# A change to a kernel

A Trainium2 kernel in Tile. Each change is traced through the code before it is run; then its result is given, and at the end why.

## The inputs

From the reference program:

~~~python
D_MODEL = 1024
BATCH = 1
SEQ = 1024
DEPTH = 2
N_META = 16
Q_BLOCK = 128
ROPE_THETA = 10000.0
EPS = 1e-6
MLA_NOPE_DIM = 128
MLA_ROPE_DIM = 64
MLA_V_DIM = 128
MLA_QK_DIM = MLA_NOPE_DIM + MLA_ROPE_DIM
MLA_HEADS = (D_MODEL // 2) // MLA_V_DIM
MLA_Q_RANK = D_MODEL // 4
MLA_KV_RANK = D_MODEL // 8
DIFF_HEAD_DIM = 64
DIFF_V_DIM = 2 * DIFF_HEAD_DIM
DIFF_HEADS = (D_MODEL // 2) // DIFF_V_DIM
MLA_OUT = MLA_HEADS * MLA_V_DIM
DIFF_OUT = DIFF_HEADS * DIFF_V_DIM
MIX_WIDTH = MLA_OUT + DIFF_OUT
IN_SIZES = (MLA_Q_RANK, MLA_KV_RANK, MLA_ROPE_DIM,
            DIFF_HEADS * 2 * DIFF_HEAD_DIM, DIFF_HEADS * 2 * DIFF_HEAD_DIM, DIFF_OUT)
IN_WIDTH = sum(IN_SIZES)
D_FF = -(-8 * D_MODEL // (3 * 256)) * 256
kernel_name = 'hymba_mla_diffattn_swiglu'
_drawn_inputs = setup_inputs
def setup_inputs(seed: int = 0) -> dict:
    key = jax.random.key(seed)
    ks = jax.random.split(key, 24)
    f32 = jnp.float32
    def w(k, shape, fan_in):
        return jax.random.normal(k, shape, f32) * (fan_in ** -0.5)
    def gain(k, shape):
        return 1.0 + 0.02 * jax.random.normal(k, shape, f32)
    return {
        'x': jax.random.normal(ks[0], (BATCH, SEQ, D_MODEL), f32),
        'meta_tokens': jax.random.normal(ks[1], (N_META, D_MODEL), f32),
        'attn_norm': gain(ks[2], (DEPTH, D_MODEL)),
        'w_in': w(ks[3], (DEPTH, D_MODEL, IN_WIDTH), D_MODEL),
        'mla_q_a_norm': gain(ks[4], (DEPTH, MLA_Q_RANK)),
        'w_q_up': w(ks[5], (DEPTH, MLA_Q_RANK, MLA_HEADS * MLA_QK_DIM), MLA_Q_RANK),
        'mla_kv_a_norm': gain(ks[6], (DEPTH, MLA_KV_RANK)),
        'w_kv_up': w(ks[7], (DEPTH, MLA_KV_RANK, MLA_HEADS * (MLA_NOPE_DIM + MLA_V_DIM)), MLA_KV_RANK),
        'mla_q_norm': gain(ks[8], (DEPTH, MLA_QK_DIM)),
        'mla_k_norm': gain(ks[9], (DEPTH, MLA_QK_DIM)),
        'diff_q_norm': gain(ks[10], (DEPTH, DIFF_HEAD_DIM)),
        'diff_k_norm': gain(ks[11], (DEPTH, DIFF_HEAD_DIM)),
        'lambda_q1': 0.1 * jax.random.normal(ks[12], (DEPTH, DIFF_HEAD_DIM), f32),
        'lambda_k1': 0.1 * jax.random.normal(ks[13], (DEPTH, DIFF_HEAD_DIM), f32),
        'lambda_q2': 0.1 * jax.random.normal(ks[14], (DEPTH, DIFF_HEAD_DIM), f32),
        'lambda_k2': 0.1 * jax.random.normal(ks[15], (DEPTH, DIFF_HEAD_DIM), f32),
        'diff_subln': gain(ks[16], (DEPTH, DIFF_V_DIM)),
        'w_o': w(ks[17], (DEPTH, MIX_WIDTH, D_MODEL), MIX_WIDTH),
        'ffn_norm': gain(ks[18], (DEPTH, D_MODEL)),
        'w_gate_up': w(ks[19], (DEPTH, D_MODEL, 2 * D_FF), D_MODEL),
        'w_down': w(ks[20], (DEPTH, D_FF, D_MODEL), D_FF),
    }
def setup_inputs(seed=0):
    import zlib
    import numpy as np
    out = dict(_drawn_inputs(seed))
    spreads = {}
    factors = {'mla_q_a_norm': 8.0,
     'mla_kv_a_norm': 8.0,
     'mla_q_norm': 8.0,
     'mla_k_norm': 8.0,
     'diff_q_norm': 3.907,
     'diff_k_norm': 4.256,
     'diff_subln': 3.709,
     'ffn_norm': 3.155}
    for name, (base, spread) in spreads.items():
        noise = np.random.default_rng([zlib.crc32(name.encode()), seed]).standard_normal(out[name].shape)
        drawn = base * np.exp(spread * noise) if base else spread * noise
        out[name] = __import__('jax').numpy.asarray(drawn.astype(out[name].dtype))
    for name, factor in factors.items():
        out[name] = (out[name] * factor).astype(out[name].dtype)
    return out
~~~

## The kernel

This version passes the check below. Parts that the changes do not touch are left out, as marked.

~~~python
import math
from contextlib import ExitStack
import concourse.bass as bass
import concourse.tile as tile
from concourse import mybir
from concourse._compat import with_exitstack
F32 = mybir.dt.float32
F32R = mybir.dt.float32r
BF16 = mybir.dt.bfloat16
I32 = mybir.dt.int32
AF = mybir.ActivationFunctionType
ALU = mybir.AluOpType
AX = mybir.AxisListType
PSUM = bass.MemoryType.PSUM
P = 128
D = 1024
NC = D // P
DEPTH = 2
SEQ = 1024
NMETA = 16
T = SEQ + NMETA
# ... lines 22 to 24 left out
HD = 64
NOPE = 128
QRANK = 256
KVRANK = 128
# ... lines 29 to 39 left out
WB = 7
CHAIN = -1000
RAWB = 3
# ... lines 43 to 55 left out
DRB = 4
# ... lines 57 to 64 left out
LATE = 3000
# ... lines 66 to 156 left out
class PoolW:
    def __init__(self, rec, cm, name, bufs):
        self.rec, self.cm, self.name, self.bufs = rec, cm, name, bufs
# ... lines 160 to 164 left out
    def tile(self, shape, dtype, tag=None, name=None, bufs=None):
        return self.rec.tile(self.pool, self.name, self.bufs, shape, dtype, tag=tag, name=name, bufs=bufs)
class Recorder:
# ... lines 168 to 173 left out
        self.ops, self.tiles, self.bias = [], {}, 0
# ... lines 175 to 178 left out
    def engine(self, eng):
        rec = self
# ... lines 181 to 184 left out
    def tile(self, pool, pname, pbufs, shape, dtype, tag=None, name=None, bufs=None):
        kw = {"name": name}
        if tag is not None:
            kw["tag"] = tag
        if bufs is not None:
            kw["bufs"] = bufs
        t = pool.tile(shape, dtype, **kw)
        key = (pname, tag or name)
        self.tiles[t.tensor.name] = {"key": key, "bufs": bufs or pbufs, "acc": [], "seq": None, "psum": bass.MemoryType.PSUM in str(t.space).upper()}
        return t
# ... lines 195 to 239 left out
    def cost(eng, name, outs, ins, kw):
# ... lines 241 to 254 left out
        if eng == "scalar":
# ... lines 256 to 258 left out
            c += 93 * sum(1 for k in ("bias", "scale") if hasattr(kw.get(k), "ap"))
# ... lines 260 to 262 left out
        if eng == "vector":
# ... lines 264 to 268 left out
            ptr = sum(1 for a in ins[1:] if name.startswith(("tensor_scalar", "scalar_tensor")) and a.shape[-1] == 1)
            return 62 + (0.52 if fast else 1.04) * n + 68 * min(ptr, 1), 150
        if eng == "gpsimd":
# ... lines 272 to 275 left out
            if name == "tensor_scalar":
                return 150 + 0.84 * n + (93 if ins[1:] and ins[1].shape[-1] == 1 else 0), 150
# ... lines 278 to 280 left out
    def transfer(args, kw):
        o = kw["out"] if "out" in kw else args[0]
        b = 1
        for s in o.shape:
            b *= s
        return b * 4 / (360.0 if o.shape[-1] >= 128 else 180.0 if o.shape[-1] >= 64 else 90.0 if o.shape[-1] >= 32 else 9.0)
    def plan(self, bias):
# ... lines 288 to 290 left out
        for nm, t in self.tiles.items():
            if t.get("all"):
                if t["seq"] is None:
                    by_tag.setdefault(t["key"], []).append(nm)
                else:
                    held[t["key"]] = held.get(t["key"], 0) + 1
        seq = {nm: k for q in by_tag.values() for k, nm in enumerate(q)}
# ... lines 298 to 301 left out
        prio = [o.prio + bias.get(o.cls, 0) for o in ops]
# ... lines 303 to 306 left out
        free, port = dict(self.free), dict(self.port)
        dma_free, load = self.dma_free, self.load
        order, got = [], set()
        def try_alloc(i):
            for nm in ops[i].allocs:
# ... lines 312 to 319 left out
                ready[i] = max(ready[i], st["free"].pop(0))
# ... lines 321 to 333 left out
        for i, o in enumerate(ops):
# ... lines 335 to 337 left out
        while done < len(ops):
# ... lines 339 to 371 left out
            order.append((t, o, end, lat0))
# ... lines 373 to 381 left out
            for nm, n in o.names:
                u = users.get(nm)
                if u:
                    u[1] = max(u[1], end + lat0)
                    u[0] -= n
                    if u[0] == 0:
                        k = self.tiles[nm]["key"]
                        if k in state:
                            state[k]["free"].append(u[1])
                            kick(k)
        return max(free.values()), order, (free, port, dma_free, load)
    def flush(self):
        for o in self.ops:
            for p in o.preds.values():
                p.succ.append(o)
            two = {"tensor", "scalar"} <= {p.eng for p in o.preds.values()}
            o.pre = {"vector": 100 if two else 25, "scalar": 40, "gpsimd": 15, "tensor": 40 if o.name == "transpose" else 0}.get(o.eng, 0)
# ... lines 399 to 418 left out
def trunk_kernel(ctx: ExitStack, tc: tile.TileContext, x, meta_tokens, attn_norm, w_in, qa_norm, w_q_up,
                 kva_norm, w_kv_up, mq_norm, mk_norm, dq_norm, dk_norm, lq1, lk1, lq2, lk2, subln, w_o,
                 ffn_norm, w_gu, w_down, rope, out):
    nc = tc.nc
    rec = Recorder(nc, lambda a: isinstance(a, bass.AP))
    A, V, G, PE = rec.engine("scalar"), rec.engine("vector"), rec.engine("gpsimd"), rec.engine("tensor")
    dma = rec.engine("sync").dma_start
    def pool(name, bufs=1, space=None, side=None):
# ... lines 427 to 431 left out
        return PoolW(rec, tc.tile_pool(name=name, bufs=bufs, **kw), name, bufs)
# ... lines 433 to 436 left out
    G.affine_select(out=maskf, in_=maskf, pattern=[[-1, P]], compare_op=ALU.not_equal, fill=1.0,
                    base=0, channel_multiplier=1)
    identr = const.tile([P, P], F32R, name="ident")
    G.tensor_copy(identr, maskf)
    ident = r32(identr)
# ... lines 442 to 444 left out
    G.affine_select(out=maskf, in_=maskf, pattern=[[-1, P]], compare_op=ALU.is_ge, fill=NEG,
                    base=0, channel_multiplier=1)
    maskb = const.tile([P, P], BF16, name="maskb")
    G.tensor_copy(maskb, maskf)
    ones = const.tile([P, 2], F32, name="ones")
    G.memset(ones, 1.0)
    def col(name, src, n):
        t = const.tile([P, n], F32, name=name)
        dma(out=t, in_=src.rearrange("(c p) -> p c", p=P))
        return t
    def acopy(o, i, scale=None):
        if scale is None:
            A.activation(o, i, AF.Copy)
        else:
            A.activation(o, i, AF.Copy, scale=scale)
    def split(hi, lo, src, scale=None, eng=A):
        if eng is G:
            G.tensor_scalar(hi, src, scale, 1.0, ALU.mult, ALU.mult)
        else:
            acopy(hi, src, scale)
        if scale is None:
            V.tensor_sub(lo, src, r32(hi))
        else:
            V.scalar_tensor_tensor(lo, src, scale, r32(hi), ALU.mult, ALU.subtract)
    def rsqrt(pl, y, m, n, eng=None, tag="rs"):
        eng = eng or V
        t = pl.tile([P, n], F32, tag=tag + "t", name=tag + "t")[:m.shape[0]]
# ... lines 472 to 482 left out
    def rsqrt_exp(pl, y, m, n, eng, tag="rs"):
        t = pl.tile([P, n], F32, tag=tag + "t", name=tag + "t")[:m.shape[0]]
        A.activation(t, m, AF.Ln)
        A.activation(y, t, AF.Exp, scale=-0.5)
# ... lines 487 to 490 left out
    def mm3(*sums):
        n = len(sums[0][1])
        for k in range(n):
            for ps, terms in sums:
                ah, al, bh, bl = terms[k]
                PE.matmul(ps, lhsT=ah, rhs=bh, start=k == 0, stop=False)
                PE.matmul(ps, lhsT=ah, rhs=bl, start=False, stop=False)
                PE.matmul(ps, lhsT=al, rhs=bh, start=False, stop=k == n - 1)
    def mm3_high(ps, terms):
        n = len(terms)
        for k, (ah, al, bh, bl) in enumerate(terms):
            PE.matmul(ps, lhsT=ah, rhs=bh, start=k == 0, stop=False)
            PE.matmul(ps, lhsT=al, rhs=bh, start=False, stop=False)
        for k, (ah, al, bh, bl) in enumerate(terms):
            PE.matmul(ps, lhsT=ah, rhs=bl, start=False, stop=k == n - 1)
    def mm_meta(ps, mt, w, cols):
        wh, wl = w
        for c in range(NC):
            for k in ((0, 1) if c < NC - 1 else (1, 0)):
                if k == 0:
                    PE.matmul(ps[0:48, cols], lhsT=mt[:, c], rhs=wh[c][:, cols], start=c == 0, stop=c == NC - 1)
                else:
                    PE.matmul(ps[0:NMETA, cols], lhsT=mt[:, c, 0:NMETA], rhs=wl[c][:, cols], start=False, stop=False)
    def meta_sum(o, ps, cols):
        if cols.start:
            G.memset(o[:NMETA, 0:cols.start], 0.0)
# ... lines 517 to 541 stand in the diff
    fc2 = lp.tile([P, NT, 3], F32, name="fc2")
    lps = []
    for l in range(DEPTH):
        lam_init = 0.8 - 0.6 * math.exp(-0.3 * l)
        V.tensor_scalar_mul(gs["g_sub"][:, l], gs["g_sub"][:, l], 1.0 - lam_init)
        rh = lp.tile([P, NT], F32, name=f"rh{l}")
        rh2 = lp.tile([P, NT], F32, name=f"rh2{l}")
        ssh = lp.tile([P, NT], F32, name=f"ssh{l}")
        ssc = lp.tile([P, NT, 3], F32, name=f"ssc{l}")
        for t in (rh, rh2, ssh, ssc):
            G.memset(t, 1.0)
# ... lines 553 to 559 stand in the diff
            V.tensor_scalar_add(nlam_all[:, l:l + 1], nlam_all[:, l:l + 1], -(0.8 - 0.6 * math.exp(-0.3 * l)))
    spill = ctx.enter_context(pool("spill", space=bass.MemoryType.DRAM))
    hsctx = ctx.enter_context(ExitStack())
    hsp = hsctx.enter_context(pool("hs0", side="left"))
    xh = hsp.tile([P, NC, T], F32R, name="hh")
    xl = hsp.tile([P, NC, T], F32R, name="hl")
    hh, hT = [xh[:, c] for c in range(NC)], [xl[:, c] for c in range(NC)]
    def first_weights(l, hd, c):
        return w_in[l, c * P:(c + 1) * P, QRANK + KVRANK + HD:QRANK + KVRANK + HD + 1536].rearrange(
            "p (i n) -> p i n", i=3)[:, :, hd * P:(hd + 1) * P]
    odp = ctx.enter_context(pool("od", bufs=4, side="right"))
    w_next, norm_next = {}, []
    def input_norm(pl, pc, tl, acc, nx):
        for t in tl:
            t0, m = tok(t)
            PE.matmul(pc[:m, t:t + 1], lhsT=acc[:, t0:t0 + m], rhs=ones[:, 0:1], start=True, stop=True)
        a_, b_ = tl[0], tl[-1] + 1
        ss, r_ = nx["ssh"], nx["rh"][:, a_:b_]
        if a_ == 0:
            V.tensor_scalar(ss[:NMETA, 0:1], pc[:NMETA, 0:1], 1.0 / D, EPS, ALU.mult, ALU.add)
        f_ = max(a_, 1)
        V.tensor_scalar(ss[:, f_:b_], pc[:, f_:b_], 1.0 / D, EPS, ALU.mult, ALU.add)
        rsqrt(pl, r_, ss[:, a_:b_], b_ - a_, tag="rn")
        V.tensor_mul(nx["rh2"][:, a_:b_], r_, r_)
    for l in range(DEPTH):
        last = l == DEPTH - 1
        g_attn, g_ffn, g_qa, g_kva, g_qk, g_sub, nlam, rh, rh2, ssh, ssc = (lps[l][k] for k in (
            "g_attn", "g_ffn", "g_qa", "g_kva", "g_qk", "g_sub", "nlam", "rh", "rh2", "ssh", "ssc"))
# ... lines 588 to 591 left out
        def rope_tables(pl, srcs, load=dma, gbias=0):
            cg = pl.tile([P, NT, 2, HD], F32, name="cg")
            sg = pl.tile([P, NT, 2, HD], F32, name="sg")
# ... lines 595 to 597 left out
            for i, src in enumerate(srcs):
                gb = pl.tile([P, 1, HD], F32, name=f"gb{i}")
                rec.bias += gbias
                dma(out=gb[:, 0, :], in_=src.partition_broadcast(P))
                rec.bias -= gbias
                V.tensor_mul(cg[:, :, i, :], cg[:, :, 1, :], gb[:, 0:1, :].to_broadcast([P, NT, HD]))
                V.tensor_mul(sg[:, :, i, :], sg[:, :, 1, :], gb[:, 0:1, :].to_broadcast([P, NT, HD]))
            return cg, sg
        def psum(cx, nm, s, x_, t, v, k_=0):
            return [cx.enter_context(pool(f"{nm}{k}{l}", bufs=n, space=PSUM)) for k, n in
                    (("psS", s), ("psX", x_), ("psT", t), ("psV", v)) + ((("psK", k_),) if k_ else ())]
        wk = {}
# ... lines 610 to 617 left out
        def scores(pi, nm, score_mms, sc, nmaps):
            c0, cn, tiles = PAIRS[pi]
            pp = wk["p"]
            probs = []
            rzs = wk["small"].tile([P, 3, 2], F32, tag="rz", name="rz", bufs=4)
            if nmaps == 2 and tiles[0] == 0:
                G.memset(rzs[:, 0], 1.0)
            for t in tiles:
                if t == 0 and last:
                    continue
                t0, rows = tok(t)
                nk = t0 + rows
# ... lines 630 to 638 left out
                zz = wk["small"].tile([P, 2, 3], F32, tag="zz", name="zz", bufs=4)
                for m in range(nmaps):
                    pm = pp.tile([P, T], F32, tag="pm", name=f"pm{nm}")
                    nb = wk["small"].tile([P, 4], F32, tag="nb", name="nb", bufs=4)
                    ex = []
                    for ti, (k0, n) in enumerate(cuts):
                        s = psS.tile([P, 512], F32, tag="s", name=f"s{nm}")
                        nn = 192 if 16 < n < 192 else n
                        mms = score_mms(m, qo, rows, k0, nn)
                        diag = k0 + n == nk
                        for i, (a_, b_) in enumerate(mms):
                            if nn == 16:
                                a_, b_ = r32(a_), r32(b_)
                            PE.matmul(s[:rows, 0:nn], lhsT=a_, rhs=b_, start=i == 0, stop=(not diag) and i == len(mms) - 1)
                        if diag:
                            PE.matmul(s[:rows, n - rows:n], lhsT=identb[:rows, :rows], rhs=maskb[:rows, :rows],
                                      start=False, stop=True)
                        V.tensor_reduce(nb[:rows, ti:ti + 1], s[:rows, 0:n], AX.X, ALU.max, negate=True)
                        ex.append((ti, k0, n, s))
                    nc_ = len(cuts)
                    if nc_ > 2:
                        V.tensor_reduce(nb[:rows, 0:1], nb[:rows, 0:nc_ - 1], AX.X, ALU.min)
                    if nc_ > 1:
                        V.scalar_tensor_tensor(nb[:rows, 3:4], nb[:rows, 0:1], nb[:rows, nc_ - 1:nc_], sc(m, t)[:rows], ALU.min, ALU.mult)
                    else:
                        V.tensor_mul(nb[:rows, 3:4], nb[:rows, 0:1], sc(m, t)[:rows])
                    for (ti, k0, n, s) in ex:
                        A.activation(pm[:rows, k0:k0 + n], s[:rows, 0:n], AF.Exp, bias=nb[:rows, 3:4],
                                     scale=sc(m, t)[:rows], accum_out=zz[:rows, m, ti:ti + 1])
                    probs.append((t, rows, qo, nk, m, pm))
                if len(cuts) > 1:
                    zs = wk["small"].tile([P, 2], F32, tag="zs", name="zs", bufs=4)
                    V.tensor_reduce(zs[:rows, 0:nmaps], zz[:rows, 0:nmaps, 0:len(cuts)], AX.X, ALU.add)
                    zs = zs[:rows, 0:nmaps]
                else:
                    zs = zz[:rows, 0:nmaps, 0]
                rz = rzs[:rows, t - tiles[0], 0:nmaps]
                V.reciprocal(rz, zs)
                if nmaps == 1:
                    pm = probs[-1][5]
                    G.tensor_scalar(pm[:rows, 0:nk], pm[:rows, 0:nk], rz, 1.0, ALU.mult, ALU.mult)
                else:
                    p0, p1 = probs[-2][5], probs[-1][5]
                    cf = wk["small"].tile([P, 1], F32, tag="cf", name="cf", bufs=2)
                    V.scalar_tensor_tensor(cf[:rows], zs[:, 0:1], nlam[:rows], rz[:, 1:2], ALU.mult, ALU.mult)
                    V.scalar_tensor_tensor(p0[:rows, 0:nk], p1[:rows, 0:nk], cf[:rows, 0:1], p0[:rows, 0:nk], ALU.mult, ALU.add)
                    probs.pop()
            return (probs, rzs) if nmaps == 2 else probs
        def values(pi, nm, probs, vt, token_major):
            c0 = PAIRS[pi][0]
            po = psV.tile([P, 512], F32, tag="v", name=f"po{nm}")
            for i, (t, rows, qo, nk, m, pm) in enumerate(probs):
                blocks = [(0, NMETA, 0)] + [(NMETA + P * b, P, b + 1) for b in range(t)]
                for g in range(0, t + 1, 4):
                    grp = blocks[g:g + 4]
                    pst = psT.tile([P, 512], F32, tag="t", name=f"pt{nm}")
                    ph = wk["pt"].tile([P, 512], F32, tag="ph", name=f"ph{nm}")
                    w = min(nk, P)
                    for gi, (k0, kn, vi) in enumerate(grp):
                        PE.transpose(pst[:w, gi * rows:gi * rows + rows], pm[:rows, k0:k0 + w], ident[:rows, :rows])
                    acopy(ph[:w, 0:len(grp) * rows], pst[:w, 0:len(grp) * rows])
                    for gi, (k0, kn, vi) in enumerate(grp):
                        p_ = ph[:w, gi * rows:gi * rows + rows]
                        if token_major:
                            PE.matmul(po[:rows, i * P:i * P + P], lhsT=p_, rhs=vt[:w, vi, :], start=vi == 0, stop=vi == t)
                        else:
                            PE.matmul(po[:, qo:qo + rows], lhsT=vt[:w, vi, :], rhs=p_, start=vi == 0, stop=vi == t)
            return po
        def compressed_norms(pl, pi, eng):
# ... lines 708 to 710 left out
            V.tensor_mul(sp, sp, rh2[:, ts_, None].to_broadcast([P, nt, 3]))
            m3 = pl.tile([P, 3, 3], F32, tag="m3", name="m3")[:, 0:nt]
            V.tensor_scalar(m3[:, :, 0:1], sp[:, :, 0:1], 1.0 / QRANK, EPS, ALU.mult, ALU.add)
            V.tensor_scalar(m3[:, :, 1:3], sp[:, :, 1:3], 1.0 / KVRANK, EPS, ALU.mult, ALU.add)
            rsqrt(pl, fp.rearrange("p a b -> p (a b)"), m3.rearrange("p a b -> p (a b)"), nt * 3, eng, tag="rc")
            eng.tensor_mul(fp, fp, rh[:, ts_, None].to_broadcast([P, nt, 3]))
            eng.tensor_mul(fc2[:, ts_], fp, fp)
        def early(k, wt, xt, raw_tile):
            for cs in (slice(0, 512), slice(512, D)):
                raw = raw_tile()
                dma(out=raw, in_=w_o[l, (HEADS + k) * P:(HEADS + k + 1) * P, cs])
                split(wt[0][:, cs], wt[1][:, cs], raw)
            split(xt[0][:, base:], xt[1][:, base:], oTd[k][:, base:])
        def early_out(wt, xt, pp, tag, cols, add):
            for c in cols:
                cs = slice(c * P, (c + 1) * P)
                for s0, n in DCH:
                    ps = pp.tile([P, 512], F32, tag=tag, name="pe")[:, 0:n]
                    mm3((ps, [(wt[0][:, cs], wt[1][:, cs], xt[0][:, s0:s0 + n], xt[1][:, s0:s0 + n])]))
                    add(c, h[:, c, s0:s0 + n], ps)
        rec.nc.scalar.preload_act_table_set("natural_log_exp_and_others")
        with ExitStack() as dctx:
            psS, psX, psT, psV, *psK = psum(dctx, "d", *DPS)
            wk["p"] = dctx.enter_context(pool(f"dp{l}", bufs=6, side="right"))
            wk["pt"] = dctx.enter_context(pool(f"dpt{l}", bufs=2, side="right"))
            wk["small"] = dctx.enter_context(pool(f"dsm{l}", bufs=3, side="right"))
# ... lines 737 to 739 left out
            xp = dctx.enter_context(pool(f"dx{l}", bufs=2, side="right"))
            wp = dctx.enter_context(pool(f"dw{l}", side="right"))
            sm = wk["small"]
            scr = hpool.tile([P, NC * T], F32R, tag="h", name="scr")
# ... lines 744 to 750 left out
            AW = QRANK + KVRANK + HD
            mt = tp.tile([P, NC, 48], F32R, name="mt")
            def meta_parts():
                for c in range(NC):
                    A.activation(mt[:, c, 0:NMETA], r32(hh[c])[:, 0:NMETA], AF.Copy)
                    V.tensor_copy(mt[:, c, NMETA:].rearrange("p (k n) -> p k n", k=2),
                                  r32(hT[c])[:, None, 0:NMETA].to_broadcast([P, 2, NMETA]))
            cdr = spill.tile([P, 2, 3, T], F32, name=f"c{l}")
            hds = spill.tile([P, NC, T], F32, name=f"hs{l}")
            def residual(c):
                for a_, b_ in ((0, 400), (400, 784), (784, T)):
                    a_ = max(a_, base)
                    hs = wp.tile([P, AW], F32, tag="raw", name="hsum", bufs=DRB)[:, 0:b_ - a_]
                    G.tensor_add(hs, r32(hh[c])[:, a_:b_], r32(hT[c])[:, a_:b_])
                    dma(out=hds[:, c, a_:b_], in_=hs)
            def x_load(t):
                t0, n = tok(t)
                sx = sm.tile([P, 3], F32, tag="sx", name="sx")
                xt = wk["p"].tile([P, T], F32, tag="pm", name="xt")
                dma(out=xt[:n, 0:D], in_=meta_tokens if t == 0 else x[0, t0 - NMETA:t0 - NMETA + n, :])
                if t in SQP:
                    q0, q1 = [wk["pt"].tile([P, 512], F32, tag="ph", name="sqx") for _ in range(2)]
# ... lines 773 to 777 left out
                for i, (a_, b_) in enumerate(() if t in SQP else ((0, 3), (3, 6), (6, 8))):
                    w = (b_ - a_) * P
                    junk = xp.tile([P, AW], F32, tag="xs", name="junk", bufs=3)
                    A.activation(junk[:n, 0:w], xt[:n, a_ * P:b_ * P], AF.Square, accum_out=sx[:n, i:i + 1])
                for a_, b_ in ((0, 4), (4, 8)):
                    pt = psS.tile([P, 512], F32, tag="s", name="px0").rearrange("p (k n) -> p k n", n=P)
                    for k in range(4):
                        PE.transpose(pt[:, k, :n], xt[:n, (a_ + k) * P:(a_ + k + 1) * P], ident[:n, :n])
# ... lines 786 to 788 left out
            def a_proj(pi):
                if pi == 0:
                    wcur["w"] = wh, wl = [], []
                    rec.bias = WBIAS
                    for c in range(NC):
                        raw = wp.tile([P, AW], F32, tag="raw", name="rawa", bufs=DRB)
                        dma(out=raw, in_=w_in[l, c * P:(c + 1) * P, 0:AW])
                        a_ = scr[:, c * AW:(c + 1) * AW]
                        b_ = scr[:, (8 + c) * AW:(9 + c) * AW]
                        split(a_, b_, raw, g_attn[:, c:c + 1])
                        wh.append(a_)
                        wl.append(b_)
                    rec.bias = 0
# ... lines 802 to 805 left out
                for t in tiles:
                    t0, n = tok(t)
                    px = psX.tile([P, 512], F32, tag="x", name="pa")
                    cx = xp.tile([P, AW], F32, tag="xs", name="cx", bufs=3)
                    if t == 0:
                        cols = slice(QRANK if last else 0, AW)
                        mm_meta(px, mt, (wh, wl), cols)
                        meta_sum(cx, px, cols)
                    else:
                        mm3((px[:n, 0:AW], [(hh[c][:, t0:t0 + n], hT[c][:, t0:t0 + n], wh[c], wl[c]) for c in range(NC)]))
                        acopy(cx[:n], px[:n, 0:AW])
                    G.tensor_copy(kr[:n, t, :], cx[:n, QRANK + KVRANK:AW])
                    sq = xp.tile([P, 256], F32, tag="sq", name="sqc")
                    for i, (a_, b_) in enumerate(((0, QRANK), (QRANK, QRANK + KVRANK), (QRANK + KVRANK, AW))):
                        A.activation(sq[:n, 0:b_ - a_], cx[:n, a_:b_], AF.Square, accum_out=ssc[:n, t, i:i + 1])
                    pt = psX.tile([P, 512], F32, tag="x", name="pct")
                    p3 = pt[:, 0:384].rearrange("p (c n) -> p c n", c=3)
                    for c in range(3):
                        PE.transpose(p3[:, c, :n], cx[:n, c * P:(c + 1) * P], ident[:n, :n])
                    cu = xp.tile([P, AW], F32R, tag="xs", name="cu", bufs=3)[:, 0:384].rearrange("p (c n) -> p c n", c=3)
                    split(cu[:, :, :n], cv[:, :, t0 - c0:t0 - c0 + n], p3[:, :, :n])
                    A.dma_start(out=cdr[:, 0, :, t0:t0 + n], in_=r32(cu[:, :, :n]))
                (G.dma_start, dma, A.dma_start)[CVQ[pi]](out=cdr[:, 1, :, c0:c0 + cn], in_=r32(cv[:, :, 0:cn]))
                if pi < FCP:
                    compressed_norms(sm, pi, G)
            def d_weights(hd):
                wcur["w"] = wh, wl = [], []
                rec.bias = WBIAS
                for c in range(NC):
                    if l > 0 and hd == 0 and c in w_next:
# ... lines 836 to 842 stand in the diff
                    a_ = scr[:, c * 384:(c + 1) * 384]
                    b_ = scr[:, (8 + c) * 384:(9 + c) * 384]
                    split(a_, b_, raw, g_attn[:, c:c + 1], G if l == 0 and hd == 0 and c in WPOOL else A)
                    wh.append(a_)
                    wl.append(b_)
                rec.bias = 0
            def d_proj(unit, _):
                hd, pi = unit
                if hd == HEADS:
                    return a_proj(pi)
                if pi == 0:
                    if hd > 0:
                        d_weights(hd)
                    for c in HC[hd]:
                        residual(c)
                    wcur["v"] = kp.tile([P, NT, P], F32, tag="vt", name="vt", bufs=2)
                    G.memset(wcur["v"][:, 0, :], 0.0)
                (wh, wl), vt, kt = wcur["w"], wcur["v"], kts[hd % 2]
                c0, cn, tiles = PAIRS[pi]
                nt = len(tiles)
                ss = sm.tile([P, 3, 4], F32, tag=f"ss{nt}", name="ss")
                rs = sm.tile([P, 3, 4], F32, tag="rs", name="rs")
                ys = []
                if nt == 3:
                    G.memset(ss, 1.0)
                pxs = {}
                for grp in ((tiles,) if pi == 3 else [(t,) for t in (tiles[-2:] + tiles[:-2] if pi == 0 and hd in TORD[l] else tiles)]):
                    sums = []
                    for t in grp:
                        t0, n = tok(t)
                        first = l > 0 and hd == 0 and pi == 1
# ... lines 874 to 877 left out
                        sums.append((pxs[t][:n, 0:384], [(hh[c][:, t0:t0 + n], hT[c][:, t0:t0 + n], wh[c], wl[c])
                                                         for c in range(NC)]))
                    if hd == 0 and pi < 2:
# ... lines 881 to 884 left out
                for ti, t in enumerate(tiles):
                    t0, n = tok(t)
                    px = pxs[t]
                    xs = xp.tile([P, AW], F32, tag="xs", name="xs", bufs=3)
                    if t == 0:
                        meta_sum(xs, px, slice(P if last else 0, 384))
                    else:
                        acopy(xs[:n, 0:256], px[:n, 0:256])
                    acopy(vt[:n, t, :], (xs if t == 0 else px)[:n, 256:384], rh[:n, t:t + 1])
                    sq = xp.tile([P, 256], F32, tag="sq", name="sq")
                    A.activation(sq[:n, 0:256], xs[:n, 0:256], AF.Square)
                    V.tensor_reduce(ss[:n, ti, :], sq[:n, 0:256].rearrange("p (m d) -> p m d", d=HD), AX.X, ALU.add)
                    y = xp.tile([P, 2, 2, HD], F32, tag="y", name="y", bufs=3)
                    w = xp.tile([P, 2, 2, HD], F32, tag="w", name="w")
                    x4 = xs[:n, 0:256].rearrange("p (i m d) -> p i m d", i=2, m=2)
                    V.tensor_mul(y[:n], x4, cg[:n, t, :, None, :].to_broadcast([n, 2, 2, HD]))
                    V.tensor_mul(w[:n], x4, sg[:n, t, :, None, :].to_broadcast([n, 2, 2, HD]))
                    G.tensor_add(y[:n, :, :, 0:32], y[:n, :, :, 0:32], w[:n, :, :, 32:64])
                    G.tensor_add(y[:n, :, :, 32:64], y[:n, :, :, 32:64], w[:n, :, :, 0:32])
                    ys.append(y)
                r2b = rh2[:, tiles[0]:tiles[0] + nt, None].to_broadcast([P, nt, 4])
                r1b = rh[:, tiles[0]:tiles[0] + nt, None].to_broadcast([P, nt, 4])
                V.scalar_tensor_tensor(ss[:, 0:nt], ss[:, 0:nt], 1.0 / HD, r2b, ALU.mult, ALU.mult)
# ... lines 908 to 913 left out
                for ti, t in enumerate(tiles):
                    t0, n = tok(t)
                    PE.transpose(pq[:, t0 - c0:t0 - c0 + n], ys[ti][:n, 0].rearrange("p m d -> p (m d)"), ident[:n, :n])
# ... lines 917 to 927 left out
                for ti, t in enumerate(tiles):
                    t0, n = tok(t)
                    V.tensor_mul(ys[ti][:n, 1], ys[ti][:n, 1], rs[:n, ti, 2:4, None].to_broadcast([n, 2, HD]))
                    PE.transpose(pk[:, t0 - c0:t0 - c0 + n], ys[ti][:n, 1].rearrange("p m d -> p (m d)"), ident[:n, :n])
# ... lines 932 to 936 left out
                def score_mms(m, qo, rows, k0, n, qt=qt, ql=ql, kt=kt):
                    return [(q_[:, m, qo:qo + rows], kt[:, m, k0:k0 + n]) for q_ in (qt, ql)]
# ... lines 939 to 947 left out
            def d_values(unit, st):
                hd, pi = unit
                if hd == HEADS:
                    return
                c0, cn, tiles = PAIRS[pi]
                probs, rz = st[0]
                f0 = probs[0][0] - tiles[0]
                tiles = [p[0] for p in probs]
                nt = len(tiles)
                po = values(pi, "d", probs, st[1], True).rearrange("p (i n) -> p i n", n=P)
                so = sm.tile([P, 3], F32, tag=f"so{nt}", name="so")
                ro = sm.tile([P, 3], F32, tag="ro", name="ro")
                ot = xp.tile([P, 3, P], F32, tag="ot", name="ot", bufs=1)
                if nt == 3:
                    G.memset(so, 1.0)
                for i, t in enumerate(tiles):
                    n = tok(t)[1]
                    sqo = xp.tile([P, P], F32, tag="sqo", name="sqo", bufs=2)
                    A.activation(sqo[:n], po[:n, i], AF.Square, scale=rz[:n, f0 + i, 0:1], accum_out=so[:n, i:i + 1])
                V.tensor_scalar(so[:, 0:nt], so[:, 0:nt], 1.0 / P, EPS, ALU.mult, ALU.add)
                rsqrt_exp(sm, ro[:, 0:nt], so[:, 0:nt], nt, G, tag="ro")
                G.tensor_mul(ro[:, 0:nt], ro[:, 0:nt], rz[:, f0:f0 + nt, 0])
                if nt == 3:
                    V.tensor_scalar_mul(ot[:NMETA, 0], po[:NMETA, 0], ro[:NMETA, 0:1])
                f_ = nt - 2
                V.tensor_mul(ot[:, f_:nt], po[:, f_:nt], ro[:, f_:nt, None].to_broadcast([P, 2, P]))
                pt = psV.tile([P, 512], F32, tag="v", name="pot")
                q0 = tok(tiles[0])[0]
                for i, t in enumerate(tiles):
                    t0, n = tok(t)
# ... lines 978 to 983 stand in the diff
                        x_load(t)
                    s_ = slice(tl[0], tl[-1] + 1)
                    V.tensor_scalar(ssh[:, s_], ssh[:, s_], 1.0 / D, EPS, ALU.mult, ALU.add)
                    rsqrt(sm, rh[:, s_], ssh[:, s_], len(tl))
                    V.tensor_mul(rh2[:, s_], rh[:, s_], rh[:, s_])
# ... lines 989 to 994 stand in the diff
                d_weights(0)
                norm_next.pop()(sm, psV.tile([P, 512], F32, tag="v", name="pc"))
            rec.bias = TLB if l == 0 else 0
            cg, sg = rope_tables(tp, (dq_norm[l], dk_norm[l]))
            rec.bias = 0
            pipeline([(hd, pi) for hd in range(HEADS + 1) for pi in range(4)], (d_proj, d_scores, d_values), DAH, DOR)
            rec.bias = EBIAS[0]
            h = hpool.tile([P, NC, T], F32, tag="h", name="h")
            eraw = wk["p"].tile([P, T], F32, tag="pm", name="eraw")
            raws = [eraw[:, 0:512], eraw[:, 512:D]]
            ewt, ext = [[wk["p"].tile([P, T], F32R, tag="pm", name=nm) for _ in range(2)] for nm in ("ewt", "ext")]
            early(0, ewt, ext, lambda: raws.pop(0))
            def add(c, o, ps):
                if c in E0V:
                    V.tensor_copy(o, ps)
                else:
                    acopy(o, ps)
            early_out(ewt, ext, psS, "s", range(NC - 1, -1, -1), add)
            rec.bias = 0
            rec.flush()
        hsctx.close()
        with ExitStack() as mctx:
            psS, psX, psT, psV, *psK = psum(mctx, "m", *MPS)
            omp = octx.enter_context(pool(f"om{l}", bufs=4, side="right"))
            oTm = [omp.tile([P, T], F32, tag="o", name=f"oTm{k}") for k in range(HEADS)]
            oT = oTm + oTd
            xp = mctx.enter_context(pool(f"mx{l}", bufs=2, side="right"))
            wp = mctx.enter_context(pool(f"mw{l}", bufs=2, side="right"))
            tp = mctx.enter_context(pool(f"mtab{l}", side="right"))
            wk["small"] = mctx.enter_context(pool(f"msm{l}", bufs=3, side="right"))
            wk["p"] = mctx.enter_context(pool(f"mp{l}", bufs=4, side="right"))
            qp = mctx.enter_context(pool(f"mq{l}", bufs=2, side="right"))
            wk["pt"] = mctx.enter_context(pool(f"mpt{l}", bufs=2, side="right"))
# ... lines 1028 to 1031 left out
            for c0, c1 in ((0, 272), (272, 528), (528, T)):
                dma(out=r32(chl)[:, :, :, c0:c1], in_=cdr[:, :, :, c0:c1])
                if c0 == 0:
                    cg, sg = rope_tables(tp, (mq_norm[l, NOPE:NOPE + HD], mk_norm[l, NOPE:NOPE + HD]), dma, GBB)
            for pi in range(FCP, 4):
                rec.bias = FCB
                compressed_norms(wk["small"], pi, V)
                rec.bias = 0
            sm = wk["small"]
            QW = NOPE + HD
            def m_weights(hd):
                rq = wp.tile([P, 2, QW], F32, tag="rq", name="rq", bufs=1)
                dma(out=rq, in_=w_q_up[l, :, hd * QW:(hd + 1) * QW].rearrange("(c p) n -> p c n", p=P))
                rkv = wp.tile([P, 2 * P], F32, tag="rkv", name="rkv", bufs=1)
                dma(out=rkv, in_=w_kv_up[l, :, hd * 256:(hd + 1) * 256])
                qh = wp.tile([P, 2, QW], F32R, tag="qh", name="qh")
                ql = wp.tile([P, 2, QW], F32R, tag="ql", name="ql")
                for c in range(2):
                    split(qh[:, c], ql[:, c], rq[:, c], g_qa[:, c:c + 1])
                kvh = wp.tile([P, 256], F32R, tag="kvh", name="kvh")
                kvl = wp.tile([P, 256], F32R, tag="kvl", name="kvl")
                split(kvh, kvl, rkv, g_kva[:, 0:1])
                wcur["w"] = qh, ql, kvh, kvl
            def m_proj(unit, _):
                hd, pi = unit
                if hd in RH:
                    k = 4 * RH.index(hd) + pi
                    for c in range(k * NC // (4 * len(RH)), (k + 1) * NC // (4 * len(RH))):
                        residual_add(c)
                if pi == 0:
                    if hd > 0:
                        m_weights(hd)
# ... lines 1064 to 1075 left out
                for ti, t in enumerate(tiles):
# ... lines 1077 to 1082 left out
                    xs = xp.tile([P, 512], F32, tag="xs", name="mxs", bufs=6)
                    if t == 0 and last:
                        G.memset(xs[:n, 0:QW], 0.0)
                    else:
                        acopy(xs[:n, 0:QW], px[:n, 0:QW])
                    acopy(xs[:n, 256:512], px[:n, 256:512])
                    V.tensor_scalar_mul(vt[:n, t, :], xs[:n, 384:512], fkv)
                    sq = xp.tile([P, QW], F32, tag="sq", name="msq")
                    A.activation(sq[:n], xs[:n, 0:QW], AF.Square, accum_out=ss[:n, ti, 0:1])
                    A.activation(sq[:n, 0:NOPE], xs[:n, 256:384], AF.Square, accum_out=ss[:n, ti, 1:2])
                    y = xp.tile([P, 256], F32, tag="y", name="my", bufs=4)
                    w = xp.tile([P, HD], F32, tag="w", name="mw")
                    xr = xs[:n, NOPE:QW]
# ... lines 1096 to 1099 left out
                    ys.append((y, xs))
                if hd == 0:
                    rec.bias = KRB
                    k_rope(pi)
                    rec.bias = 0
# ... lines 1105 to 1117 left out
                for ti, t in enumerate(tiles):
                    t0, n = tok(t)
                    PE.transpose(pq[:, t0 - c0:t0 - c0 + n], ys[ti][1][:n, 0:128], ident[:n, :n])
                split(qt[:, 0, 0:cn], qt[:, 1, 0:cn], pq[:, 0:cn], g_qk[:, 0:1])
                pk = (psK[0] if psK else psT).tile([P, 512], F32, tag="k" if psK else "t", name="mpk")
                for ti, t in enumerate(tiles):
# ... lines 1124 to 1126 left out
                    PE.transpose(pk[:, t0 - c0:t0 - c0 + n], ys[ti][0][:n, 128:256], ident[:n, :n])
                split(kt[:, 0, c0:c0 + cn], kt[:, 1, c0:c0 + cn], pk[:, 0:cn])
                pr_ = (psK[0] if psK else psT).tile([P, 512], F32, tag="k" if psK else "t", name="mpr")
                for ti, t in enumerate(tiles):
                    t0, n = tok(t)
                    PE.transpose(pr_[:, t0 - c0:t0 - c0 + n], ys[ti][0][:n, 0:128], ident[:n, :n])
# ... lines 1133 to 1139 left out
                def score_mms(m, qo, rows, k0, n, qt=qt, kt=kt):
                    q_ = [qt[:, i, qo:qo + rows] for i in range(4)]
# ... lines 1142 to 1147 left out
            def early_add(m):
                def add(c, o, ps):
                    if c % 4 < m:
                        et = cp_.tile([P, 512], F32, tag="et", name="et", bufs=ETB)[:, 0:ps.shape[-1]]
# ... lines 1152 to 1158 left out
            early(1, *e1, lambda: cp_.tile([P, 512], F32, tag="et", name="raw", bufs=ETB))
            def residual_add(c):
                for s0, n in DCH:
                    et = cp_.tile([P, 512], F32, tag="et", name="hr", bufs=ETB)[:, 0:n]
                    dma(out=et, in_=hds[:, c, s0:s0 + n])
                    G.tensor_add(h[:, c, s0:s0 + n], h[:, c, s0:s0 + n], et)
            def k_rope(pi):
                tl = PAIRS[pi][2]
                ts_, nt = slice(tl[0], tl[-1] + 1), len(tl)
                w = xp.tile([P, 2, 3, HD], F32, tag="wr", name="wr", bufs=1)[:, :, 0:nt]
# ... lines 1169 to 1173 left out
            def m_scores(unit, st):
                if unit == (0, 0):
                    rec.bias = EBIAS[1]
                    early_out(*e1, psS, "s", range(NC), early_add(2))
                    rec.bias = 0
# ... lines 1179 to 1184 left out
            pipeline([(hd, pi) for hd in range(HEADS) for pi in range(4)], (m_proj, m_scores, m_values), MAH, MOR)
            ews = cp_.tile([P, 6, T], F32R, tag="ch", name="ews")
            ewt, ext = [ews[:, 0], ews[:, 1]], [ews[:, 2], ews[:, 3]]
            rec.bias = EBIAS[2]
            early(2, ewt, ext, lambda: cp_.tile([P, 512], F32, tag="et", name="raw", bufs=ETB))
            rec.bias = EBIAS[3]
            early_out(ewt, ext, psX, "x", range(NC), early_add(1))
            rec.bias = 0
            rec.flush()
# ... lines 1194 to 1201 left out
        hsp = hsctx.enter_context(pool(f"hs{l + 1}", bufs=NC, side="left"))
        adr = spill.tile([P, NJ // 2 - 2, 7, HN], F32, name=f"a{l}")
        adp = spill.tile([P, 4, T], F32, name=f"ap{l}")
        hdr = spill.tile([P, NC, T], F32, name=f"h{l}")
        with ExitStack() as fctx:
            wp = fctx.enter_context(pool(f"fw{l}", bufs=WB, side="right"))
# ... lines 1208 to 1215 left out
            def halves(nm):
                t = {k: hsp.tile([P, T], F32R, tag=nm, name=f"{nm}{k}") for k in sorted(range(NC), key=lambda k: k - 4 in EARLY)}
                return [t[k] for k in range(NC)]
            def raw_tile(src, nm, nb=4):
                raw = wp.tile([P, T], F32, tag="raw", name=nm, bufs=RAWB)[:, 0:256 * nb].rearrange("p (c n) -> p c n", c=nb)
                dma(out=raw, in_=src.rearrange("(c p) n -> p c n", p=P))
                return raw
            def operand(src):
                nb = src.shape[1]
                hi = wp.tile([P, 4, P], F32R, tag="wh", name="wh")[:, 0:nb]
                lo = wp.tile([P, 4, P], F32R, tag="wl", name="wl")[:, 0:nb]
                split(hi, lo, src)
                return hi, lo
            def product(ps, n, w, b, s0, first, stop=True, more=False):
                kw = dict(skip_group_check=True) if more else {}
                wh, wl = w
                for c in range(len(b)):
                    bh, bl = (x[:, s0:s0 + n] for x in b[c])
                    PE.matmul(ps, lhsT=wh[:, c], rhs=bh, start=first and c == 0, stop=False, **kw)
                    PE.matmul(ps, lhsT=wh[:, c], rhs=bl, start=False, stop=False, **kw)
                    PE.matmul(ps, lhsT=wl[:, c], rhs=bh, start=False, stop=stop and c == len(b) - 1, **kw)
# ... lines 1237 to 1240 left out
            def squares(acc, src, n, first):
                if first:
                    A.activation(acc, src, AF.Square)
                else:
                    sq = tp.tile([P, UW], F32, tag="s1", name="sqf")
                    A.activation(sq[:, 0:n], src, AF.Square)
# ... lines 1247 to 1249 left out
            hn = [None] * NC
# ... lines 1251 to 1281 left out
            def combos(ck):
# ... lines 1283 to 1290 left out
                xs = [(r32(hn[c]), r32(hn[c + 4])) for c in range(4)]
# ... lines 1292 to 1465 left out
            places = [(omp, "o")] * 2 + [(hsp, "nh"), (hsp, "nl")] * NC + [(odp, "o")] * 4 + [(omp, "o")] * 2
            count = [0]
            def place(nm):
                pl, tag = places[count[0] % len(places)]
                count[0] += 1
                return pl.tile([P, T], F32R, tag=tag, name=nm)
# ... lines 1472 to 1487 left out
                        rb = wp.tile([P, T], F32, tag="raw", name="rb", bufs=RAWB)[:, 0:1024].rearrange("p (j n) -> p j n", j=2)
                        dma(out=rb, in_=w_down[l, r0 + 4 * P:r0 + 6 * P, 256 * p:256 * p + 512].rearrange("(j p) n -> p j n", p=P))
                    rd = wp.tile([P, T], F32, tag="raw", name="rd2", bufs=RAWB)[:, 0:1024].rearrange("p (q j n) -> p q j n", q=2, j=2)
# ... lines 1491 to 1569 left out
            for j0 in (0, NJ - 2):
# ... lines 1571 to 1577 left out
                    ra = wp.tile([P, T], F32, tag="raw", name="ra", bufs=RAWB)
# ... lines 1579 to 1585 left out
                        rd = wp.tile([P, T], F32, tag="raw", name="rd", bufs=RAWB)[:, 0:D].rearrange("p (j n) -> p j n", j=2)
# ... lines 1587 to 1595 left out
                if final and not last:
                    for c in range(WN):
                        w2 = odp.tile([P, T], F32R, tag="o", name="wnext")
                        raw = wp.tile([P, T], F32, tag="raw", name="rawn", bufs=RAWB)[:, 0:384]
# ... lines 1600 to 1655 left out
def kernel(**inputs):
# ... lines 1657 to 1664 left out
    for name, arr in feeds:
        a = _np.ascontiguousarray(arr)
        arrays[f"in_{name}_dram"] = a
        args.append(nc.dram_tensor(f"in_{name}_dram", a.shape, _mybir.dt.from_np(a.dtype), kind="ExternalInput").ap())
    for i, (shape, dtype) in enumerate(_OUTS):
        dt = _mybir.dt.from_np(_np.dtype(dtype))
        args.append(nc.dram_tensor(f"out_{i}_dram", shape, dt, kind="ExternalOutput").ap())
# ... lines 1672 to 1677 left out
~~~

## The check

Each version is built for the chip and then run in the instruction-level simulator with its race detector on. The run must end, and the outputs must be finite and agree with the reference within bounds. A version can fail by a data race, a semaphore race, a deadlock, NaN or inf, wrong values, a read of memory that it has not written, or a refusal by the build. The simulator fills memory that was never written with NaN and refuses most reads of bytes that still belong to an earlier tile. Tile gives a tile its slot at its first write; tiles of one tag take their slots in the order in which the code first writes them, while other ready work may be reordered; a deadlock over slots is found when the kernel is built. The race detector takes semaphore waits and drains, with what follows from them, as order. Queue order serves between TensorE's matmuls and transposes, except in the row-tile case below; on another engine it does not order a compute instruction's write after an earlier compute instruction's read, whatever the distance. It also counts as data races, when nothing orders them, two engines on one PSUM bank and 32-partition quadrant, reads included; two matmuls from different row tiles of one tiling mode into one bank and quadrant; and two Pool instructions in which different Q7 cores both read or both write the same 16 partitions, the cores being counted from each operand's start partition. A wait on an engine's compute instruction covers its earlier compute instructions. Most reads of SBUF or PSUM bytes last written under another tensor's name are refused, padding included.

## Change 1, to the kernel above

~~~diff
--- before.py
+++ after.py
@@ -517,25 +517,41 @@
         acopy(o[:NMETA, cols], ps[0:NMETA, cols])
         V.tensor_add(o[:NMETA, cols], o[:NMETA, cols], ps[32:32 + NMETA, cols])
     lp = ctx.enter_context(pool("layers", side="left"))
-    def gain(name, src, n, late=True):
-        t = lp.tile([P, DEPTH, n], F32, name=name)
-        rec.bias = LATE if late else 0
-        dma(out=t, in_=src.rearrange("l (c p) -> p l c", p=P))
+    GAINS = (("g_ffn", ffn_norm), ("g_qa", qa_norm), ("g_kva", kva_norm), ("g_sub", subln), ("g_k", mk_norm[:, 0:NOPE]),
+             ("g_qk", mq_norm[:, 0:NOPE]))
+    gs, places, row = {"g_attn": lp.tile([P, DEPTH, NC], F32, name="g_attn")}, [], 0
+    gall = lp.tile([P, DEPTH * (NC + 6) + 4 * DEPTH], F32, name="gains")
+    for name, src in GAINS:
+        n = DEPTH * src.shape[1] // P
+        gs[name] = gall[:, row:row + n].rearrange("p (l n) -> p l n", l=DEPTH)
+        places.append((row, n, src.rearrange("l (c p) -> (l c) p", p=P)))
+        row += n
+    lamv = gall[:HD, row:row + 4 * DEPTH].rearrange("p (k l) -> p l k", k=4)
+    g_k = gs.pop("g_k")
+    lams = lp.tile([P, DEPTH, 2], F32, name="lams")
+    lam4 = lp.tile([HD, DEPTH, 2], F32, name="lam4")
+    nlam_all = lp.tile([P, DEPTH], F32, name="nlam")
+    def first_gains(pl, pp):
+        rows = pl.tile([P, 448], F32, tag="xs", name="grow", bufs=3)[:DEPTH * NC, 0:P]
+        dma(out=rows, in_=attn_norm.rearrange("l (c p) -> (l c) p", p=P))
+        pg = pp.tile([P, 512], F32, tag="v", name="pga")[:, 0:DEPTH * NC]
+        PE.transpose(pg, rows, ident[:DEPTH * NC, :DEPTH * NC])
+        V.tensor_copy(gs["g_attn"].rearrange("p l c -> p (l c)"), pg)
+    def other_gains(pl, pp):
+        rec.bias = LATE
+        n_ = row + 4 * DEPTH
+        rows = pl.tile([P, 448], F32, tag="xs", name="grow2", bufs=3)[:n_, 0:P]
+        G.memset(rows, 0.0)
+        for r, n, src in places:
+            A.dma_start(out=rows[r:r + n], in_=src)
+        for k, src in enumerate((lq1, lk1, lq2, lk2)):
+            A.dma_start(out=rows[row + k * DEPTH:row + (k + 1) * DEPTH, 0:HD], in_=src)
+        pg = pp.tile([P, 512], F32, tag="v", name="pgo")[:, 0:n_]
+        PE.transpose(pg, rows, ident[:n_, :n_])
+        V.tensor_copy(gall, pg)
+        V.tensor_mul(gs["g_qk"], gs["g_qk"], g_k)
+        V.tensor_mul(lam4, lamv[:, :, 0::2], lamv[:, :, 1::2])
         rec.bias = 0
-        return t
-    gs = dict(g_attn=gain("g_attn", attn_norm, NC, False), g_ffn=gain("g_ffn", ffn_norm, NC), g_qa=gain("g_qa", qa_norm, 2),
-              g_kva=gain("g_kva", kva_norm, 1), g_sub=gain("g_sub", subln, 1))
-    g_k = gain("g_k", mk_norm[:, 0:NOPE], 1)
-    gs["g_qk"] = gain("g_qk", mq_norm[:, 0:NOPE], 1)
-    V.tensor_mul(gs["g_qk"], gs["g_qk"], g_k)
-    lams = lp.tile([P, DEPTH, 2], F32, name="lams")
-    lam4 = lp.tile([HD, DEPTH, 4], F32, name="lam4")
-    nlam_all = lp.tile([P, DEPTH], F32, name="nlam")
-    rec.bias = LATE
-    for k, src in enumerate((lq1, lk1, lq2, lk2)):
-        dma(out=lam4[:, :, k], in_=src.rearrange("l d -> d l"))
-    rec.bias = 0
-    V.tensor_mul(lam4[:, :, 0:2], lam4[:, :, 0::2], lam4[:, :, 1::2])
     kr = lp.tile([P, NT, HD], F32, name="kr")
     G.memset(kr, 0.0)
     fc = lp.tile([P, NT, 3], F32, name="fc")
@@ -553,7 +569,7 @@
         lps.append(dict({k: v[:, l] for k, v in gs.items()}, nlam=nlam_all[:, l:l + 1], rh=rh, rh2=rh2, ssh=ssh, ssc=ssc))
     def lambdas(pp):
         pl = pp.tile([P, 512], F32, tag="v", name="pl")
-        PE.matmul(pl[:, 0:2 * DEPTH], lhsT=ones[:HD, 0:1].to_broadcast([HD, P]), rhs=lam4[:, :, 0:2], start=True, stop=True)
+        PE.matmul(pl[:, 0:2 * DEPTH], lhsT=ones[:HD, 0:1].to_broadcast([HD, P]), rhs=lam4, start=True, stop=True)
         A.activation(lams.rearrange("p a b -> p (a b)"), pl[:, 0:2 * DEPTH], AF.Exp)
         V.tensor_sub(nlam_all, lams[:, :, 1], lams[:, :, 0])
         for l in range(DEPTH):
@@ -836,7 +852,12 @@
                         wh.append(w_next[c][0])
                         wl.append(w_next[c][1])
                         continue
-                    raw = wp.tile([P, AW], F32, tag="raw", name="raw", bufs=DRB)[:, 0:384]
+                    if l == 0 and hd == 0 and c >= DRB:
+                        if c % 2 == 0:
+                            two = wk["p"].tile([P, T], F32, tag="pm", name="raw2")
+                        raw = two[:, 384 * (c % 2):384 * (c % 2) + 384]
+                    else:
+                        raw = wp.tile([P, AW], F32, tag="raw", name="raw", bufs=DRB)[:, 0:384]
                     rec.bias = RLB[c] if l == 0 and hd == 0 else WBIAS
                     dma(out=raw.rearrange("p (i n) -> p i n", i=3), in_=first_weights(l, hd, c))
                     rec.bias = WBIAS
@@ -978,6 +999,7 @@
                     PE.transpose(pt[:, t0 - q0:t0 - q0 + n], ot[:n, i], ident[:n, :n])
                 acopy(oTd[hd][:, q0:c0 + cn], pt[:, 0:c0 + cn - q0], g_sub)
             if l == 0:
+                first_gains(xp, psV)
                 for pi in range(4):
                     tl = PAIRS[pi][2]
                     for t in tl:
@@ -989,6 +1011,7 @@
                     if pi == 0:
                         meta_parts()
                         d_weights(0)
+                other_gains(xp, psV)
                 lambdas(psV)
             else:
                 meta_parts()
~~~

### Trace

1. The diff, in order.
- Hunk 1 removes `gain` and its eight small strided loads plus the four lambda loads. It adds `gall` [128, 36] in pool `layers`, with views of it in `gs`, `g_k` and `lamv`. It shrinks `lam4` to [64, 2, 2]. It adds two deferred functions: `first_gains` and `other_gains`. Each uses tag `xs` (SBUF) and tag `v` (PSUM).
- Hunk 2: `lambdas` takes `rhs=lam4` whole.
- Hunk 3: for l = 0, hd = 0, c >= 4 the raw weights go to tag `pm` tiles `raw2`, two chunks per tile.
- Hunk 4 calls `first_gains(xp, psV)` before the token loads.
- Hunk 5 calls `other_gains(xp, psV)` before `lambdas(psV)`.

2. Row counts of `gall`. g_ffn gives 2*1024/128 = 16 (rows 0–15), g_qa 4 (16–19), g_kva 2 (20–21), g_sub 2 (22–23), g_k 2 (24–25), g_qk 2 (26–27). `row` ends at 28. The tile width is `DEPTH * (NC + 6) + 4 * DEPTH` = 28 + 8 = 36, and `n_` = 36. The counts agree, and each view "p (l n) -> p l n" matches the source order "(l c) p".

3. Lambda columns. Source k lands in rows 28 + 2k and 29 + 2k, columns 0:64. After the transpose, `lamv` at (p, l, k) is column 28 + 2k + l, which is right. `lamv[:, :, 0::2]` holds lq1 and lq2, and `lamv[:, :, 1::2]` holds lk1 and lk2. The product is [64, 2, 2], the shape of `lam4`. The old code kept the same two products in columns 0:2, so hunk 2's `rhs=lam4` has the same four columns. Closed.

4. Is `rows` in `other_gains` fully written before the transpose reads it? `G.memset(rows, 0.0)` covers [36, 128]; the loads then fill 28 rows of 128 columns and 8 rows of 64. Columns 64:128 of the lambda rows stay zero. `first_gains` fills [16, 128] by one load, since `attn_norm` has 2*8 rows. Both are covered.

5. Operands of the transposes. `PE.transpose(pg, rows, ident[:n_, :n_])` has input [36, 128], identity [36, 36] and output [128, 36] in PSUM. `x_load` has the same form with `xt[:n, ...]` and `ident[:n, :n]`. Output is 144 bytes per partition, inside one 2 KiB bank. VectorE then copies PSUM to SBUF with one PSUM input, which the Trainium skill's PSUM page permits. DMA touches only SBUF and DRAM here. The `xs` width of 448 equals `AW` = 256 + 128 + 64. Closed.

6. One source is a slice: `mk_norm[:, 0:NOPE]` has row pitch 192 and is regrouped as "(l c) p" with c of size 1. Whether the rearrange accepts merging a size-1 dim with a pitch of 192 depends on the builder, whose code is not printed. It stays open and carries no weight.

7. Who writes `gall`, and who reads it first in code order? The only full writer is `V.tensor_copy(gall, pg)` in `other_gains`, called by hunk 5 inside the `if l == 0` branch of the layer loop, after all four token groups and `d_weights(0)`. Readers must come after that call. Candidates include `split(... g_qa ...)`, `g_kva`, `g_qk`, and `acopy(oTd[hd][...], ..., g_sub)` in `d_values`; the code that runs them is called after `other_gains`. Those are ordered well.

8. One more reader stands between hunks 1 and 2, in unchanged code, in the setup loop:
`V.tensor_scalar_mul(gs["g_sub"][:, l], gs["g_sub"][:, l], 1.0 - lam_init)`.
Hunk 1's old text ends at line 541 (`fc`), and hunk 2 starts at line 553; the lines between are printed and not altered. In the old code `gs["g_sub"]` was filled by `gain("g_sub", subln, 1)` before this loop. Is there still an earlier writer? At this point `gall` has only been created by `lp.tile`; no `dma`, memset or copy has touched it. The functions `first_gains` and `other_gains` are only defined. So there is none.

9. By hand: at l = 0 the operand is `gall[:, 22:23]`, at l = 1 `gall[:, 23:24]`, both in place over 128 partitions. The first one reads 128 never-written words. It is the first write of `gall` too, so Tile gives the tile its slot with this instruction, and the same instruction reads it. Could the scheduler move the multiply after the copy? The multiply is traced first and writes columns that `V.tensor_copy(gall, pg)` writes later, so the dependency runs from multiply to copy. Both are recorded in that order, so the read always precedes the fill.

10. Consequence if the read were let through: the product is NaN, then `V.tensor_copy(gall, pg)` overwrites columns 22 and 23 with bare `subln`. The factor 1 - lam_init is lost: 0.8 at l = 0 (lam_init = 0.2), and about 0.645 at l = 1 (lam_init = 0.8 - 0.6*0.741 = 0.355). The differential heads would come out 1.25 and about 1.55 times too large, since `g_sub` is the last scale before `oTd`. That is a second failure, met later.

11. `g_attn` order: the views in `lps` are built at setup without a read, and the first read is in `split(a_, b_, raw, g_attn[:, c:c + 1], ...)` inside `d_weights(0)`, after `first_gains`. `g_k` and `g_qk` are multiplied only inside `other_gains`, after the copy. Only `g_sub` was left behind.

12. Hunk 3: for c = 4 a tile `two` is taken and `raw = two[:, 0:384]`; c = 5 uses `two[:, 384:768]`; c = 6 takes another tile, c = 7 its second half. T = 1040, so 768 fits. Every column read by `split` is written by that chunk's `dma`. `two` is bound at c = 4 before c = 5 uses it, since for l = 0 the `w_next` branch is not taken. Pool `dp` has 6 slots of `pm`; the two tiles are released after their splits. Those splits need `g_attn`, written before in code, so no cycle shows.

13. Name `places`: it is rebound later in the FFN part of the same function, with `places = [(omp, "o")] * 2 + ...`. `other_gains` reads it when called at l = 0 in the differential part, before that rebinding, so it still sees the list of rows. Closed.

14. Weighing: the unwritten read of `gall` columns 22 and 23 by the setup multiply happens on every schedule, near the start. The lost 1 - lam_init factor is equally certain but shows only in the output. The rearrange of step 6 is merely possible. The forecast is a refusal at the read of unwritten memory.

Verdict before the run: it reads memory that it has not written, or goes out of bounds (chance of passing: 3 in 100).

### Result

The version read memory that it had not written, or went out of bounds.

~~~text
RuntimeError: Attempt to read data for sbuf tensor gains_72 (id: 12) accessed memory that's uninitialized
~~~

## Trying a fix

Step 8 found this fault: the message's `gains_72` is `gall`, named "gains", and the setup multiply on `gs["g_sub"]` reads it unwritten. The factor must follow `V.tensor_copy(gall, pg)`; inside `other_gains` it also precedes every reader.

~~~diff
--- before.py
+++ after.py
@@ -550,4 +550,6 @@
         PE.transpose(pg, rows, ident[:n_, :n_])
         V.tensor_copy(gall, pg)
+        for l in range(DEPTH):
+            V.tensor_scalar_mul(gs["g_sub"][:, l], gs["g_sub"][:, l], 1.0 - (0.8 - 0.6 * math.exp(-0.3 * l)))
         V.tensor_mul(gs["g_qk"], gs["g_qk"], g_k)
         V.tensor_mul(lam4, lamv[:, :, 0::2], lamv[:, :, 1::2])
@@ -560,5 +562,4 @@
     for l in range(DEPTH):
         lam_init = 0.8 - 0.6 * math.exp(-0.3 * l)
-        V.tensor_scalar_mul(gs["g_sub"][:, l], gs["g_sub"][:, l], 1.0 - lam_init)
         rh = lp.tile([P, NT], F32, name=f"rh{l}")
         rh2 = lp.tile([P, NT], F32, name=f"rh2{l}")
~~~

The first access to `gall` becomes the full copy of 36 columns, and columns 22 and 23 are then scaled once each, before `d_values` uses `g_sub`. No tile is added, so space is unchanged. The loop's `l` is local to `other_gains`. What remains is a fault that the first one hid, one met only later in the run. No such fault shows in the printed lines, so a pass is likely. Chance of passing: 87 in 100.

The patched version passed the check.

The run confirms that the moved scale ends the refusal and that the outputs agree with the reference; the patched version was not run on a chip. The patch cures the fault: the factor is now applied to the loaded gains. It adds no order beyond that need and keeps the batched loads. It leaves `lam_init` without a use in the printed setup loop. Hunk 3 was not tested alone.

## Why change 1 failed

The rule that decides the case is the check's: a VectorE instruction may not read memory that the program has not written. In the kernel before the change the same multiply was protected by `gain("g_sub", subln, 1)`, whose load preceded it in code.

A chip would be harmed too (not run): the later copy overwrites the early product, so the unscaled `subln` reaches `acopy(oTd[hd][...], ..., g_sub)`, and the heads come out 1.25 times too large at l = 0 and about 1.55 times at l = 1.

The trace in hindsight. Steps 8 and 9 decided it, and both hold. Recounted against the code: `row` = 28, `n_` = 36, g_sub in columns 22 and 23, lam_init 0.2 and about 0.356, factors 0.8 and about 0.644, ratios 1.25 and about 1.55. Step 10's 0.355 and 0.645 differ only by rounding. Two counts are false, though neither bears on the verdict: step 1 speaks of eight loads through `gain`, and the old code calls it seven times; step 6 says that one source is a slice, and there are two, `mk_norm[:, 0:NOPE]` and `mq_norm[:, 0:NOPE]`. Step 6 was left open on the builder; the program was built and ran, so the result settles that the regrouping of both slices is accepted. The lost factor of step 10 is absent from the patched version, which scales after the copy. Step 12 rested on the left-out rest of the pool's use; the patched version, with that hunk unchanged, passed in the simulator.

To carry over. When a load is deferred into a function called later, list every unchanged instruction between the old load and the new call that reads that buffer, in-place updates included; each must come after the new write.
